# A change to a kernel

A Trainium2 kernel in raw Bass. Each change is traced through the code before it is run; then its result is given, and at the end why.

## The inputs

From the reference program:

~~~python
D_MODEL = 1024
BATCH = 1
SEQ = 2048
DEPTH = 1
MLA_HEADS = 4
QK_NOPE_DIM = 128
QK_ROPE_DIM = 64
QK_DIM = QK_NOPE_DIM + QK_ROPE_DIM
V_HEAD_DIM = 128
Q_LORA_RANK = 512
KV_LORA_RANK = 256
MLA_WIDTH = MLA_HEADS * V_HEAD_DIM
ROPE_THETA = 10000.0
Q_BLOCK = 128
POOL_WINDOWS = (2, 4, 8, 16)
POOL_GROUPS = len(POOL_WINDOWS)
POOL_WIDTH = D_MODEL - MLA_WIDTH
POOL_GROUP_DIM = POOL_WIDTH // POOL_GROUPS
MIX_WIDTH = MLA_WIDTH + POOL_WIDTH
IN_SPLITS = (Q_LORA_RANK, KV_LORA_RANK, QK_ROPE_DIM, MLA_WIDTH, POOL_WIDTH, POOL_WIDTH)
IN_WIDTH = sum(IN_SPLITS)
RMS_EPS = 1e-6
LN_EPS = 1e-5
N_META = 16
MIX_WIDTH_2 = D_MODEL
ATTN_WIDTH = MIX_WIDTH_2 // 2
HGRN_WIDTH = MIX_WIDTH_2 - ATTN_WIDTH
ATTN_HEADS = 8
ATTN_HEAD_DIM = ATTN_WIDTH // ATTN_HEADS
KV_RANK = 128
IDX_HEADS = 4
IDX_DIM = 64
TOPK_MAX = 256
HGRN_EXPAND = 128
HGRN_HEADS = HGRN_WIDTH // HGRN_EXPAND
HGRN_CHUNK = 64
REL_BUCKETS = 32
REL_MAX_DIST = 128
DN_ALPHA = (2 * DEPTH) ** 0.25
EPS = 1e-6
def setup_inputs(seed=0):
    out = dict(first_inputs(seed))
    for name, value in second_inputs(seed + 1).items():
        if name != "x":
            out[name + "_2"] = value
    return out
def setup_inputs(seed=0):
    import zlib
    import numpy as np
    out = dict(_drawn_inputs(seed))
    spreads = {}
    factors = {'q_norm_g': 8.0,
     'w_uq': 3.011,
     'kv_norm_g': 8.0,
     'pool_scale': 3.042,
     'ln_b': 2.718,
     'meta_tokens_2': 7.056,
     'rel_bias_2': 8.0,
     'kv_norm_g_2': 8.0,
     'hgrn_norm_g_2': 2.89,
     'ln_b_2': 2.676}
    for name, (base, spread) in spreads.items():
        noise = np.random.default_rng([zlib.crc32(name.encode()), seed]).standard_normal(out[name].shape)
        drawn = base * np.exp(spread * noise) if base else spread * noise
        out[name] = __import__('jax').numpy.asarray(drawn.astype(out[name].dtype))
    for name, factor in factors.items():
        out[name] = (out[name] * factor).astype(out[name].dtype)
    return out
~~~

## The kernel

This version passes the check below. Parts that the changes do not touch are left out, as marked.

~~~python
import concourse.bass as bass
import numpy as np
from concourse import mybir
from contextlib import ExitStack
D = 1024
S = 2048
P = 128
KC = D // P
TB = 512
G = S // TB
NB = S // P
BG = TB // P
# ... lines 13 to 15 left out
QK_DIM = 192
# ... lines 17 to 24 left out
H3 = 4
LEVELS = (64, 32, 16, 8, 4, 2, 1)
NEAR = 2 * P
ROUNDS = 24
# ... lines 29 to 40 left out
NVEC = _at
# ... lines 42 to 69 left out
    for st in mla_steps(g):
# ... lines 71 to 105 left out
def index_rows(g, blocks):
# ... lines 107 to 144 stand in the diff
    last = plain.index(("decayed", g, 1))
    total = sum(weight_of_step(st) for st in plain[first + 1:last])
    passed, r = 0.0, 0
    for n, st in enumerate(plain):
        yield st
        if n == first:
            yield ("range", g, st[2])
# ... lines 152 to 158 stand in the diff
                due -= 1
        if st[0] == "index_row" and st[3] == len(index_chunks(BG * g + st[2])) - 1 and n < first:
            yield ("range", g, st[2])
        if n == last:
            yield ("ranked", g)
    assert r == 2 * ROUNDS
def tiles_of(step):
    kind, g = step[0], step[1]
    if kind == "level":
# ... lines 168 to 175 stand in the diff
        return [("h_t", *step[1:], e) for e in range(2)]
    if kind == "index_row":
        return [("index", BG * g + step[2], step[3], h) for h in range(HI)]
    if kind in ("2square", "2scale", "2store", "begun", "range", "bracket", "round", "ranked", "h_inverse"):
# ... lines 180 to 185 left out
def far_chunks(i):
    n = keys_of(i) - near_width(i)
    return [(c, min(TB, n - c)) for c in range(0, n, TB)]
# ... lines 189 to 191 left out
def needs_topk(i):
    return keys_of(i) > TOPK
# ... lines 194 to 203 left out
PAIRS = H2 // 2
# ... lines 205 to 207 left out
def attention_steps(g):
# ... lines 209 to 219 stand in the diff
        yield from [("turn", u, e, c) for e in range(2) for c in range(min(2, count))]
        if p == PAIRS - 1:
            yield ("meta_turn", i)
        for c in range(max(1, count - 1)):
            if c > 0:
                yield from [("turn", u, e, c + 1) for e in range(2)]
            last = c == max(1, count - 1) - 1
# ... lines 227 to 240 left out
def tiles_of_attention(g):
    units = pair_units(g)
    for st in attention_steps(g):
# ... lines 244 to 251 left out
        elif st[0] == "meta_turn":
# ... lines 253 to 258 stand in the diff
    users = [v for v in range(u) if slot_no(g, v) == slot_no(g, u)]
# ... lines 260 to 276 left out
        for step in second_steps(g):
# ... lines 278 to 285 left out
    kind = name[0]
# ... lines 287 to 290 left out
    if kind in ("xq", "gate_a", "u", "gate_b"):
        return ("w_in_q", 4 * ("xq", "gate_a", "u", "gate_b").index(kind) + name[2])
    if kind in ("q_nope", "q_rope"):
# ... lines 294 to 298 left out
    if kind in SECOND_CHUNKS:
# ... lines 300 to 318 left out
def program(nc, A, out_t):
# ... lines 320 to 328 left out
    with ctx:
        def sem(name):
            return ctx.enter_context(nc.semaphore(name))
        def alloc(stack, name, shape, dt=f32):
            return stack.enter_context(nc.sbuf_tensor(name, shape, dt))
        ring = [alloc(ctx, f"weights{i}", [P, KC * P]) for i in range(SLOTS)]
        ident = alloc(ctx, "ident", [P, P])
        ones = alloc(ctx, "ones", [P, P])
        vec = alloc(ctx, "vec", [P, NVEC])
        eps = alloc(ctx, "eps", [P, 2])
        even_odd = [alloc(ctx, f"group_{n}", [P, KC, TB]) for n in ("even", "odd")]
        y_all = alloc(ctx, "y_all", [P, KC, TB])
        probs = alloc(ctx, "probs", [P, 2 * S])
        prob_t = alloc(ctx, "prob_t", [P, PT_SLOTS, TB])
        gate = alloc(ctx, "gate", [P, 4, TB])
        std = alloc(ctx, "std", [P, TB])
        rstd = alloc(ctx, "rstd", [P, TB])
        tmp = alloc(ctx, "tmp", [P, 2, TB])
        o_sb = alloc(ctx, "o_sb", [P, TB])
# ... lines 348 to 372 left out
        two = ExitStack()
        kh = alloc(two, "kh", [P, G, PAIRS, TB])
        v2 = alloc(two, "v2", [P, NB, TB])
        qa = alloc(two, "qa", [P, 4, TB])
        pt_last = alloc(two, "pt_last", [P, TB])
        wi = alloc(two, "wi", [P, BG, HI])
        bias = alloc(two, "bias", [P, H2, NEAR])
        state = alloc(two, "state", [P, H3, P])
# ... lines 381 to 396 left out
        m2 = alloc(two, "m2", [P, 2, H2])
        sums2 = alloc(two, "sums2", [P, 2, H2])
        lb = alloc(two, "lb", [P, 2, H3])
# ... lines 400 to 405 stand in the diff
        spread_1 = prob_t[:, 0, :].rearrange("p (n q) -> p n q", q=QUAD)
# ... lines 407 to 409 left out
        hf, hk, hb, hqb = (probs[:, n * 1024:(n + 1) * 1024].rearrange("p (e t) -> p e t", e=2) for n in range(4))
        ki = gate[:, :, :].rearrange("p j t -> p (j t)")
        qi = prob_t[:, 0:2, :]
        INDEX_END = 2 * S - 5 * P
        c_g = index[:, INDEX_END:INDEX_END + TB]
# ... lines 415 to 434 left out
        kd_t = prob_t[:, 0:2, :]
        def x_of(g):
            return even_odd[g % 2]
        def y_of(g):
# ... lines 439 to 444 stand in the diff
            return x_of(g)[:, 0:4, :].rearrange("p k t -> p (k t)").rearrange("p (h n) -> p h n", h=H2)
# ... lines 446 to 463 left out
        tile_ready = sem("tile_ready")
# ... lines 465 to 470 left out
        dve_step = sem("dve_step")
# ... lines 472 to 494 left out
        std_read = sem("std_read")
        c_normed = sem("c_normed")
        lb_arg = sem("lb_arg")
        lb_exp = sem("lb_exp")
        f_made = sem("f_made")
        f_log = sem("f_log")
# ... lines 501 to 503 left out
        lev_made = sem("lev_made")
# ... lines 505 to 510 stand in the diff
        counted = sem("counted")
# ... lines 512 to 526 left out
        gates_made = sem("gates_made")
# ... lines 528 to 537 left out
            def step(eng, ins):
                count[0] += 1
                ins.then_inc(semaphore, 1)
                eng.wait_ge(semaphore, count[0])
# ... lines 542 to 544 left out
        def wait_tile(eng, *name):
            eng.wait_ge(tile_ready, T[name] + 1)
        def wait_drained(eng, *name):
            n = T[name]
            eng.wait_ge(drained[n % RING], n // RING + 1)
        def bank(*name):
            return banks[T[name] % RING]
        def drains(ins, *name):
            ins.then_inc(drained[T[name] % RING], 1)
# ... lines 554 to 572 left out
        def normalise(tag, g, dve, step, V):
# ... lines 574 to 578 left out
            else:
                V.reciprocal(rstd[:], std[:]).then_inc(std_read, 1)
                dve.wait_ge(std_read, N_STD[g] + 1)
            V.tensor_tensor(x_t[:], x_t[:], rstd[:].unsqueeze(1).broadcast_to([P, KC, TB]), ALU.mult).then_inc(scaled, 1)
# ... lines 583 to 589 left out
        def wait_y_free(eng, g):
            if g > 0:
                wait_tile(eng, "2var", g - 1)
            else:
# ... lines 594 to 608 stand in the diff
        def _(sp):
            first_constants = ((vec[:], A["vec"]), (pos_qi, A["pos_q"]), (pos_k4_i, A["pos_k4"]), (pos_i, A["pos_k"].broadcast_to([P, S])),
                               (w_ukv, A["w_ukv"]), (ident[:], A["ident"]), (pool_w[:], A["pool_w"]), (pool_cnt[:], A["pool_cnt"]))
# ... lines 612 to 670 left out
        def _(pool):
# ... lines 672 to 702 left out
            for g in range(G):
# ... lines 704 to 708 left out
                for j in range(4):
# ... lines 710 to 712 left out
                    for s in range(j + 1):
# ... lines 714 to 716 left out
                        dst = u_sum[:, s % 2, :]
# ... lines 718 to 729 left out
            for g in range(G):
# ... lines 731 to 735 left out
                for pair in range(2):
                    pool.wait_ge(f_summed, 2 * g + pair + 1)
                    for k, w in enumerate(LEVELS):
# ... lines 739 to 742 left out
                        mid = b[:, :, w - 1:w].broadcast_to([P, 2 * TB // (2 * w), w])
                        pool.tensor_tensor(e[:, :, 0:w], mid, b[:, :, 0:w], ALU.subtract).then_inc(lev_diff, 1)
                        pool.tensor_tensor(e[:, :, w:2 * w], b[:, :, w:2 * w], mid, ALU.subtract).then_inc(lev_diff, 1)
# ... lines 746 to 752 stand in the diff
                    wn = near_width(i)
# ... lines 754 to 761 left out
        def _(act):
# ... lines 763 to 875 left out
            def relus(i, c):
                wide_ = index_chunks(i)[c][1]
                for h in range(HI):
# ... lines 879 to 882 left out
                    drains(A_(tmp[:, m % 2, 0:wide_], bank("index", i, c, h)[:, 0:wide_], ACT.Relu,
                              scale=DH2 ** -0.5), "index", i, c, h)
# ... lines 885 to 896 left out
            def decays(g, pair):
                he = he_of(g)
                act.wait_ge(lev_made, level_no(g, pair, len(LEVELS) - 1))
                step(act, A_(decay[:], hb.rearrange("p e (b t) -> p e b t", b=BG)[:, :, :, P - 1], ACT.Exp))
                A_(he[1], hb, ACT.Exp).then_inc(lev_exp, 1)
                act.wait_ge(lev_diff, 15 * (2 * g + pair + 1))
                A_(he[0], he[0], ACT.Exp).then_inc(lev_exp, 1)
            def act_level(g, pair, lev):
                he = he_of(g)
# ... lines 906 to 911 stand in the diff
                    kind = st[0]
# ... lines 913 to 923 stand in the diff
                        gain_and_store("2", st[1], out_t, stored2)
                    elif kind == "round":
                        signs_of(g, st[2], st[3])
                    elif kind == "hq":
                        h = st[2]
                        wait_tile(act, *st)
                        if h == 2:
# ... lines 931 to 937 stand in the diff
                    elif kind == "2var":
                        act.wait_ge(std_read, N_STD[g - 1])
                        root(st, D, 1)
                    elif kind == "gate_h":
                        wait_y_free(act, g)
                        wait_tile(act, *st)
                        drains(A_(y_of(g)[:, 4 + st[2], :], bank(*st)[:], ACT.Copy), *st)
                    elif kind == "gate2":
# ... lines 946 to 948 left out
                        drains(A_(gate[:, st[2], :], bank(*st)[:], ACT.Copy), *st)
                    elif kind == "i":
                        wait_tile(act, *st)
                        drains(A_(h_i[:, st[2], :], bank(*st)[:], ACT.Copy), *st)
                    elif kind == "index_row":
                        relus(BG * g + st[2], st[3])
                    elif kind == "c":
                        wait_tile(act, *st)
                        step(act, A_(o_sb[:], bank(*st)[:], ACT.Square))
# ... lines 958 to 970 stand in the diff
                        drains(A_(kh[:, g, st[2], :], bank(*st)[:], ACT.Copy), *st)
                    elif kind == "level":
# ... lines 973 to 975 left out
                    elif kind == "decayed":
                        pair = st[2]
                        for b in range(BG):
# ... lines 979 to 1003 stand in the diff
                units = pair_units(g)
                for st in attention_steps(g):
                    kind = st[0]
                    if kind == "turn":
# ... lines 1008 to 1012 left out
                        if m >= 2:
# ... lines 1014 to 1019 stand in the diff
# ... lines 1020 to 1028 left out
                    elif kind == "meta_turn":
# ... lines 1030 to 1033 left out
                        drains(A_(pm_t[:], bank("pm_t", i)[:, 0:P], ACT.Copy), "pm_t", i)
# ... lines 1035 to 1041 left out
            for c in range(KC):
                act.wait_ge(tail_scaled, c + 1)
                A_(x_t[:, c, :], x_t[:, c, :], ACT.Identity, scale=vec[:, gain + c:gain + c + 1],
                   bias=vec[:, shift + c:shift + c + 1]).then_inc(x_out, 1)
        @block.vector
        def _(dve):
# ... lines 1048 to 1162 left out
                            wait_tile(dve, "score", i, h, r)
                            drains(V.tensor_tensor_reduce(out=probs_1[n % 2][:, r * TB:(r + 1) * TB], in0=bank("score", i, h, r)[:],
                                                          in1=mask[:, i % 2, r * TB:(r + 1) * TB], scale=1.0, scalar=-HUGE,
                                                          op0=ALU.add, op1=ALU.max, accum_out=stat[:, r:r + 1]), "score", i, h, r)
# ... lines 1167 to 1243 left out
            dve.wait_ge(f_log, 1)
# ... lines 1245 to 1248 left out
            V.tensor_tensor(me3, mb3[:, :, META - 1:META].broadcast_to([P, H3, META]), mb3, ALU.subtract).then_inc(lev_diff_meta, 1)
# ... lines 1250 to 1253 left out
            drains(V.tensor_copy(state[:], bank("m_u")[:].rearrange("p (h v) -> p h v", h=H3)), "m_u")
# ... lines 1255 to 1257 left out
            for j in range(4):
# ... lines 1259 to 1270 stand in the diff
                    for b in range(BG):
                        src = hf[:, e, b * P:(b + 1) * P]
                        ins = V.tensor_tensor_scan(hb[:, e, b * P:(b + 1) * P], src, src, 0.0, ALU.add, ALU.bypass)
# ... lines 1274 to 1278 left out
            def invert_heads(g, pair):
# ... lines 1280 to 1293 stand in the diff
                dst = index_of(i)[:, at:at + wide_]
# ... lines 1295 to 1299 left out
                for h in range(HI):
# ... lines 1301 to 1304 left out
                    if h == 0:
                        V.tensor_scalar(dst, src, w, None, ALU.mult).then_inc(index_added, 1)
# ... lines 1307 to 1385 left out
            def beside(i, p):
# ... lines 1387 to 1391 left out
            def decayed(g, pair, lev):
# ... lines 1393 to 1397 left out
            for g in range(G):
                he, ha, near = he_of(g), ha_of(g), near_of(g)
                for st in second_steps(g):
# ... lines 1401 to 1403 left out
                    elif kind == "2scale":
                        normalise("2", st[1], dve, step, V)
# ... lines 1406 to 1411 stand in the diff
                        if pair == 0 and g > 0:
                            wait_y_free(dve, g)
                            step(dve, V.memset(ha, 0.0))
                        for e in range(2):
                            wait_drained(dve, "hq", g, 2 * pair + e)
# ... lines 1417 to 1425 stand in the diff
                            step(dve, V.tensor_copy(ki[e * DH2:(e + 1) * DH2, g * TB:(g + 1) * TB], bank(*st)[0:DH2, :]))
                        drains(V.tensor_copy(o_sb[DH2:P, :], bank(*st)[DH2:P, :]), *st)
# ... lines 1428 to 1434 left out
                    elif kind == "level":
# ... lines 1436 to 1438 left out
                        if lev == len(LEVELS):
                            lev_wait(g, pair, len(LEVELS))
# ... lines 1441 to 1443 left out
                        for e in range(2):
                            wait_tile(dve, "level", g, pair, lev, e)
# ... lines 1446 to 1459 left out
                            drains(V.copy_predicated(*later), "level", g, pair, lev, e)
# ... lines 1461 to 1468 left out
                    elif kind == "round":
                        if st[2] > 0 and st[3] == 0:
                            halve(g, st[2] - 1)
# ... lines 1472 to 1502 stand in the diff
                        i = st[1]
# ... lines 1504 to 1507 left out
                        if i == 0:
                            drains(V.tensor_tensor(s_meta[:], src, bias[:, :, P - META:P], ALU.add), "score_m", i)
# ... lines 1510 to 1531 left out
                    elif kind == "exp":
                        u = st[1]
                        i, p = units[u]
                        last = len(far_chunks(i)) + 1
# ... lines 1536 to 1587 left out
        def _(pe):
            M = nc.tensor.matmul
            done = [0]
            def claim(*name):
                assert T[name] == done[0]
                done[0] += 1
                n = T[name]
                if n >= RING:
                    pe.wait_ge(drained[n % RING], n // RING)
# ... lines 1597 to 1778 left out
            ins.then_inc(tile_ready, 1)
            pe.wait_ge(t5_here, 32)
            for j in range(4):
                claim("t5", j)
                M(bank("t5", j)[:], anti, index[:, j * TB:(j + 1) * TB], start=True, stop=True).then_inc(tile_ready, 1)
            def index_scores(i, c):
                b = i % BG
                at, wide_ = index_chunks(i)[c]
                for h in range(HI):
                    claim("index", i, c, h)
# ... lines 1789 to 1794 stand in the diff
                    claim("h_t", g, pair, e)
                    for b in range(BG):
                        ins = nc.tensor.transpose(bank("h_t", g, pair, e)[:, b * P:(b + 1) * P],
                                                  head_inv[:, e, b:b + 1].broadcast_to([P, P]), ident[:])
                    ins.then_inc(tile_ready, 1)
            for g in range(G):
                wait_x(pe, g, G + 2 * (g // 2))
                he, ha = he_of(g), ha_of(g)
                for st in second_steps(g):
# ... lines 1804 to 1810 left out
                    elif kind == "i":
                        b = st[2]
                        claim(*st)
                        for k in range(KC):
                            w = weights(("w_i", (g,), k // 2))
                            ins = M(bank(*st)[:], x_of(g)[:, k, b * P:(b + 1) * P], w[:, (k % 2) * TB:(k % 2 + 1) * TB],
                                    start=(k == 0), stop=(k == KC - 1))
                        ins.then_inc(tile_ready, 1)
# ... lines 1819 to 1832 stand in the diff
                        wait_drained(pe, "ki", g)
                        claim(*st)
# ... lines 1835 to 1837 left out
                        ins.then_inc(tile_ready, 1)
                    elif kind == "level":
# ... lines 1840 to 1842 left out
                        for e in range(2):
                            claim(*st, e)
                            for b in range(BG):
                                cols = slice(b * P, (b + 1) * P)
# ... lines 1847 to 1857 left out
                    elif kind == "decayed":
                        pair = st[2]
                        pe.wait_ge(lev_made, level_no(g, pair, len(LEVELS) + 1) + 1)
                        for b in range(BG):
                            name = ("kd_t", g, pair, b)
                            claim(*name)
                            for e in range(2):
                                ins = nc.tensor.transpose(bank(*name)[:, e * P:(e + 1) * P], he[0][:, e, b * P:(b + 1) * P], ident[:])
                            ins.then_inc(tile_ready, 1)
                        for e in range(2):
# ... lines 1868 to 1901 stand in the diff
                    wait_drained(pe, "qa", g, j)
                    wait_drained(pe, "kh", g, j)
                for b in range(BG):
                    wait_drained(pe, "v2", g, b)
                units = pair_units(g)
                for st in attention_steps(g):
# ... lines 1908 to 1963 left out
                    elif kind == "meta_turn":
# ... lines 1965 to 1967 left out
                        nc.tensor.transpose(bank("pm_t", i)[:, 0:P], p_meta[:], ident[:]).then_inc(tile_ready, 1)
                    elif kind == "meta_value":
                        i = st[1]
                        wait_drained(pe, "pm_t", i)
                        for p in range(PAIRS):
# ... lines 1973 to 1978 stand in the diff
                        i = st[1]
# ... lines 1980 to 1983 left out
                        ins.then_inc(tile_ready, 1)
                pe.wait_ge(y2_made, BG * (g + 1))
                pe.wait_ge(h_free, H3 * (g + 1))
# ... lines 1987 to 2011 left out
    for pair in range(2):
# ... lines 2013 to 2075 left out
~~~

## The check

Each version is built for the chip and then run in the instruction-level simulator with its race detector on. The run must end, and the outputs must be finite and agree with the reference within bounds. A version can fail by a data race, a semaphore race, a deadlock, NaN or inf, wrong values, a read of memory that it has not written, or a refusal by the build. The simulator fills memory that was never written with NaN and refuses most reads of bytes that still belong to an earlier tile. The race detector takes semaphore waits and drains, with what follows from them, as order. Queue order serves between TensorE's matmuls and transposes, except in the row-tile case below; on another engine it does not order a compute instruction's write after an earlier compute instruction's read, whatever the distance. It also counts as data races, when nothing orders them, two engines on one PSUM bank and 32-partition quadrant, reads included; two matmuls from different row tiles of one tiling mode into one bank and quadrant; and two Pool instructions in which different Q7 cores both read or both write the same 16 partitions, the cores being counted from each operand's start partition. A wait on an engine's compute instruction covers its earlier compute instructions. Most reads of SBUF or PSUM bytes last written under another tensor's name are refused, padding included.

## Change 1, to the kernel above

~~~diff
--- before.py
+++ after.py
@@ -107,38 +107,42 @@
     return [("index_row", g, b, c) for b in blocks if needs_topk(BG * g + b) for c in range(len(index_chunks(BG * g + b)))]
 def spread(rows, n):
     return [rows[len(rows) * k // n:len(rows) * (k + 1) // n] for k in range(n)]
-def heads_steps(g, pair, fillers, beside):
+def level_steps(g, pair, fillers):
     yield ("begun", g, pair)
     for lev in range(len(LEVELS) + 1):
         yield from fillers[lev]
         yield ("level", g, pair, lev)
-    if pair == 0:
-        yield ("c_sq", g)
+def chunk_steps(g, pair, turning, adding):
     yield ("decayed", g, pair)
-    for b in range(BG):
-        yield ("chunk", g, pair, b)
-        yield from beside[b]
-    yield ("h_norm", g, pair)
+    yield ("o_h", g, pair, 0)
+    yield from turning
+    yield from [("u_h", g, pair, b) for b in range(BG)]
+    yield from adding
+    yield from [("o_h", g, pair, b) for b in range(1, BG)]
 def plain_steps(g):
-    kh = [[("kh", g, b)] for b in range(BG)]
-    v2 = [[("v2", g, b)] for b in range(BG)]
-    gate_h = [[("c", g)]] + [[("gate_h", g, j)] for j in range(3)]
+    kh = [("kh", g, b) for b in range(BG)]
+    v2 = [("v2", g, b) for b in range(BG)]
     norm = {k: [(k, g - 1)] if g > 0 else [] for k in ("2mean", "2square", "2var", "2scale", "2store")}
     first, last = spread(index_rows(g, (0, 1)), 4), spread(index_rows(g, (2, 3)), 4)
     yield from [("ki", g), *norm["2mean"], ("qi", g, 0), ("qi", g, 1), *norm["2square"], ("wi", g), ("f", g, 0), *norm["2var"], *first[0],
                 *norm["2scale"], ("f", g, 1), *first[1], ("hq", g, 0), *norm["2store"], *first[2], ("hq", g, 1), *first[3]]
-    yield from heads_steps(g, 0, [[("i", g, b)] + last[b] for b in range(BG)] + gate_h, v2)
-    yield from [("f", g, 2), ("h_inverse", g, 0), ("f", g, 3), ("h_turn", g, 0), ("hq", g, 2), ("hq", g, 3), ("gate_h", g, 3)]
-    yield from heads_steps(g, 1, [[("qa", g, j)] for j in range(4)] + [[("gate2", g, j)] for j in range(4)], kh)
-WEIGHT_OF_STEP = {"f": 7.0, "hq": 7.0, "gate_h": 7.0, "gate2": 7.0, "qa": 7.0, "c": 7.0, "level": 2.0, "chunk": 3.0,
-                  "decayed": 2.0, "h_norm": 3.0, "v2": 1.0}
-UNWEIGHTED = (("gate_h", 3), ("hq", 3), ("qa", 0))
+    yield from level_steps(g, 0, [[("i", g, b)] + last[b] for b in range(BG)]
+                           + [[("c", g)], [("gate_h", g, 0), ("c_sq", g)], [("gate_h", g, 1)], [("gate_h", g, 2)]])
+    yield ("f", g, 2)
+    yield from chunk_steps(g, 0, v2[0:2], [("f", g, 3)])
+    yield from v2[2:4] + [("c_turn", g), ("hq", g, 2), ("h_norm", g, 0), ("hq", g, 3), ("h_inverse", g, 0), ("gate_h", g, 3)]
+    yield from level_steps(g, 1, [[], [("gate2", g, 0), ("h_turn", g, 0)]] + [[("gate2", g, j)] for j in range(1, 4)]
+                           + [[("qa", g, j)] for j in range(3)])
+    yield ("qa", g, 3)
+    yield from chunk_steps(g, 1, kh[0:2], kh[2:4])
+WEIGHT_OF_STEP = {"f": 7.0, "hq": 7.0, "gate_h": 7.0, "gate2": 7.0, "qa": 7.0, "c": 7.0, "level": 2.0, "h_norm": 1.0}
+UNWEIGHTED = (("gate_h", 3), ("hq", 3))
+CLOSED = ("decayed", "o_h", "u_h", "v2", "kh", "c_sq", "c_turn", "h_inverse")
 def weight_of_step(st):
     return 0.0 if (st[0], st[2:]) in [(kind, (j,)) for kind, j in UNWEIGHTED] else WEIGHT_OF_STEP.get(st[0], 0.0)
 def held(plain, n):
     st, after = plain[n], plain[n + 1]
-    return any(a[0] == "c_sq" or (a[0] == "level" and a[2] == 0 and a[3] == len(LEVELS)) for a in (st, after)) \
-        or (st[0] == "level" and st[2] == 0 and st[3] == len(LEVELS) - 1)
+    return any(a[0] == "level" and a[3] == len(LEVELS) for a in (st, after)) or (st[0] == "level" and st[3] == len(LEVELS) - 1)
 def second_steps(g):
     plain = list(plain_steps(g))
     first = max(n for n, st in enumerate(plain) if st[0] == "index_row")
@@ -152,7 +156,7 @@
             yield ("bracket", g)
         if first < n < last:
             passed += weight_of_step(st)
-            due = 0 if held(plain, n) else 2 * ROUNDS if st[0] not in ("decayed", "chunk", "v2", "kh") else 1
+            due = 0 if held(plain, n) or st[0] in CLOSED else 2 * ROUNDS
             while due > 0 and r < 2 * ROUNDS and passed >= (r + 0.5) * total / (2 * ROUNDS):
                 yield ("round", g, r // 2, r % 2)
                 r += 1
@@ -168,8 +172,8 @@
         return [(*step, e) for e in range(2)]
     if kind == "decayed":
         return [("kd_t", *step[1:], b) for b in range(BG)]
-    if kind == "chunk":
-        return [("o_h", *step[1:]), ("u_h", *step[1:])]
+    if kind == "c_turn":
+        return [("c_t", g)]
     if kind == "h_norm":
         return [("h_sq", *step[1:])]
     if kind == "h_turn":
@@ -209,11 +213,14 @@
     units = pair_units(g)
     def scores(u):
         i, p = units[u]
-        return ([("meta_score", i)] if p == 0 else []) + [("score", u, c) for c in range(len(far_chunks(i)) + 1)] + [("exp", u)]
+        return ([("meta_score", i)] if p == 0 else []) + [("score", u, c) for c in range(len(far_chunks(i)) + 1)] \
+            + ([("h_norm", g, 1)] if u == 0 else []) + [("exp", u)]
     for u in range(LEAD[g]):
         yield from scores(u)
-        if u == 0 and g >= 2:
-            yield ("heads", g)
+        if u == 0:
+            yield ("h_inverse", g, 1)
+            if g >= 2:
+                yield ("heads", g)
     for u, (i, p) in enumerate(units):
         count = prob_tiles(i)
         ahead = scores(u + LEAD[g]) if u + LEAD[g] < len(units) else []
@@ -253,6 +260,8 @@
             yield ("pm_t", st[1])
         elif st[0] == "shares":
             yield ("share_t", st[1])
+        elif st[0] == "h_norm":
+            yield ("h_sq", g, 1)
         elif st[0] == "heads":
             yield from [("h_t", g, 1, e) for e in range(2)]
 def last_user(g, u):
@@ -400,6 +409,8 @@
         head_std = alloc(two, "head_std", [P, 2, BG])
         head_inv = alloc(two, "head_inv", [P, 2, BG])
         decay = alloc(two, "decay", [P, 2, BG])
+        c_std = alloc(two, "c_std", [P, BG])
+        c_inv = alloc(two, "c_inv", [P, BG])
         two.close()
         probs_1 = probs[:, 0:S], probs[:, S:2 * S]
         turned_1 = lat[:, :, :].rearrange("p j t -> p (j t)").rearrange("p (k q) -> p k q", k=NB)
@@ -439,6 +450,14 @@
             return y_all
         def he_of(g):
             return y_of(g)[:, 0:2, :], kh[:, g, 0:2, :]
+        def forget_of(g, pair):
+            return he_of(g)[0] if pair else hf
+        def outputs_of(pair):
+            return hb if pair else qa[:, 0:2, :]
+        def squares_of_heads(pair):
+            return hk if pair else qa[:, 2:4, :]
+        def state_of(pair, e, b):
+            return hk[:, e, (b - 1) * P:b * P] if 0 < b < BG else state[:, 2 * pair + e, :]
         def ha_of(g):
             return y_of(g)[:, 2:4, :]
         def near_of(g):
@@ -505,6 +524,7 @@
         h_free = sem("h_free")
         o_squared = sem("o_squared")
         heads_inverse = sem("heads_inverse")
+        c_inverse = sem("c_inverse")
         u_meta = sem("u_meta")
         lev_diff_meta = sem("lev_diff_meta")
         index_added = sem("index_added")
@@ -594,15 +614,7 @@
                 wait_tile(eng, "1var", G - 1)
         def level_no(g, pair, k):
             return (2 * g + pair) * (len(LEVELS) + 2) + k
-        C_STD, N_STD = {}, {}
-        reads = 1
-        for g in range(G):
-            for st in second_steps(g):
-                if st[0] == "c_sq":
-                    C_STD[g] = reads
-                    reads += 1
-            N_STD[g] = reads
-            reads += 1
+        N_STD = {g: 1 + g for g in range(G)}
         def halved(ap, w):
             return ap.rearrange("p e (n t) -> p (e n) t", t=2 * w)
         @block.sync
@@ -746,7 +758,7 @@
                     pool.wait_ge(lev_made, level_no(g, pair, len(LEVELS)))
                     b, e = halved(hb, P // 2), halved(he[0], P // 2)
                     pool.tensor_tensor(e, b[:, :, P - 1:P].broadcast_to([P, 2 * BG, P]), b, ALU.subtract).then_inc(lev_diff, 1)
-                wait_tile(pool, "gate2", g, 3)
+                wait_tile(pool, "qa", g, 3)
                 for b in range(BG):
                     i = BG * g + b
                     pool.wait_ge(sel_made, i + 1)
@@ -906,6 +918,16 @@
                 if lev < len(LEVELS):
                     act.wait_ge(lev_diff, 15 * (2 * g + pair) + 2 * (lev + 1))
                     A_(he[lev % 2], he[lev % 2], ACT.Exp).then_inc(lev_exp, 1)
+            def gates_and_roots(g, pair):
+                gates = y_of(g)[:, 4:7, :] if pair == 0 else y_of(g)[:, 7, :]
+                for j in (range(3) if pair == 0 else (3,)):
+                    wait_drained(act, "gate_h", g, j)
+                A_(gates, gates, ACT.Silu).then_inc(gates_made, 1)
+                wait_tile(act, "h_sq", g, pair)
+                if 2 * g + pair > 0:
+                    act.wait_ge(heads_inverse, 2 * g + pair)
+                drains(A_(head_std[:].rearrange("p e b -> p (e b)"), bank("h_sq", g, pair)[:, 0:2 * BG], ACT.Sqrt,
+                          scale=1.0 / P, bias=eps[:, 0:1]), "h_sq", g, pair)
             for g in range(G):
                 he = he_of(g)
                 for st in second_steps(g):
@@ -913,11 +935,11 @@
                     if kind == "f":
                         h = st[2]
                         if h == 2:
-                            wait_tile(act, "u_h", g, 0, BG - 1)
+                            wait_tile(act, "kd_t", g, 0, BG - 1)
                         elif h == 0 and g == 0:
                             act.wait_ge(u_meta, 2)
                         wait_tile(act, *st)
-                        drains(A_(hf[:, h % 2, :], bank(*st)[:], ACT.Sigmoid), *st)
+                        drains(A_(forget_of(g, h // 2)[:, h % 2, :], bank(*st)[:], ACT.Sigmoid), *st)
                     elif kind == "2square":
                         squares_of("2", st[1], y_of(g))
                     elif kind == "2store":
@@ -931,7 +953,7 @@
                             act.wait_ge(lev_made, level_no(g, 1, 0))
                         if h % 2 == 0:
                             act.wait_ge(f_made, 2 + 2 * g + h // 2)
-                            A_(hf, hf, ACT.Ln).then_inc(f_log, 1)
+                            A_(hf, forget_of(g, h // 2), ACT.Ln).then_inc(f_log, 1)
                         drains(A_(hqb[:, h % 2, :], bank(*st)[:], ACT.Silu), *st)
                     elif kind == "begun":
                         act_level(g, st[2], 0)
@@ -958,13 +980,16 @@
                         drains(A_(c_g, bank(*st)[:], ACT.Copy, scale=vec[:, VEC["kv_g2"]:VEC["kv_g2"] + 1]), *st)
                     elif kind == "c_sq":
                         wait_tile(act, *st)
-                        act.wait_ge(std_read, C_STD[g])
-                        drains(A_(std[:], bank(*st)[:], ACT.Sqrt, scale=1.0 / P, bias=eps[:, 0:1]), *st)
+                        if g > 0:
+                            act.wait_ge(c_inverse, g)
+                        drains(A_(c_std[:], bank(*st)[:, 0:BG], ACT.Sqrt, scale=1.0 / P, bias=eps[:, 0:1]), *st)
                     elif kind == "v2":
                         wait_tile(act, *st)
-                        drains(A_(v2[:, BG * g + st[2], :], bank(*st)[:], ACT.Copy), *st)
+                        act.wait_ge(c_inverse, g + 1)
+                        drains(A_(v2[:, BG * g + st[2], :], bank(*st)[:], ACT.Copy, scale=c_inv[:, st[2]:st[2] + 1]), *st)
                     elif kind == "qa":
                         wait_tile(act, *st)
+                        act.wait_ge(h_free, H3 * g + 2)
                         drains(A_(qa[:, st[2], :], bank(*st)[:], ACT.Copy, scale=DH2 ** -0.5), *st)
                     elif kind == "kh":
                         wait_tile(act, *st)
@@ -979,25 +1004,19 @@
                             wait_tile(act, "kd_t", g, pair, b)
                             drains(A_(kd_t[:, b // 2, (b % 2) * 256:(b % 2) * 256 + 256], bank("kd_t", g, pair, b)[:, 0:256],
                                       ACT.Copy), "kd_t", g, pair, b)
-                    elif kind == "chunk":
+                    elif kind == "o_h":
                         pair, b = st[2], st[3]
-                        wait_tile(act, "o_h", g, pair, b)
-                        drains(A_(hb[:, :, b * P:(b + 1) * P], bank("o_h", g, pair, b)[:, 0:256].rearrange("p (e t) -> p e t", e=2),
-                                  ACT.Copy, scale=P ** -0.5), "o_h", g, pair, b)
+                        o_heads = outputs_of(pair)
+                        wait_tile(act, *st)
+                        drains(A_(o_heads[:, :, b * P:(b + 1) * P], bank(*st)[:, 0:256].rearrange("p (e t) -> p e t", e=2),
+                                  ACT.Copy, scale=P ** -0.5), *st)
+                        if b == BG - 1:
+                            for a in range(BG):
+                                wait_drained(act, "o_h", g, pair, a)
+                            wait_drained(act, "u_h", g, pair, BG - 1)
+                            A_(squares_of_heads(pair), o_heads, ACT.Square).then_inc(o_squared, 1)
                     elif kind == "h_norm":
-                        pair = st[2]
-                        for b in range(BG):
-                            wait_drained(act, "o_h", g, pair, b)
-                        A_(hk, hb, ACT.Square).then_inc(o_squared, 1)
-                        gates = y_of(g)[:, 4:7, :] if pair == 0 else y_of(g)[:, 7, :]
-                        for j in (range(3) if pair == 0 else (3,)):
-                            wait_drained(act, "gate_h", g, j)
-                        A_(gates, gates, ACT.Silu).then_inc(gates_made, 1)
-                        wait_tile(act, "h_sq", g, pair)
-                        if 2 * g + pair > 0:
-                            act.wait_ge(heads_inverse, 2 * g + pair)
-                        drains(A_(head_std[:].rearrange("p e b -> p (e b)"), bank("h_sq", g, pair)[:, 0:2 * BG], ACT.Sqrt,
-                                  scale=1.0 / P, bias=eps[:, 0:1]), "h_sq", g, pair)
+                        gates_and_roots(g, 0)
                 for j in range(4):
                     wait_drained(act, "gate2", g, j)
                 A_(gate[:], gate[:], ACT.Silu).then_inc(gates_made, 1)
@@ -1014,6 +1033,8 @@
                             act.wait_ge(pv2_done, m - 1)
                         drains(A_(prob_slots[2 * (m % 2) + e][:, 0:wide_], bank("p2_t", i, 2 * p + e, c)[:, 0:wide_], ACT.Copy),
                                "p2_t", i, 2 * p + e, c)
+                    elif kind == "h_norm":
+                        gates_and_roots(g, 1)
                     elif kind == "exp":
                         u = st[1]
                         i, p = units[u]
@@ -1259,12 +1280,18 @@
                 wait_tile(dve, "t5", j)
                 drains(V.tensor_copy(bias[:, 2 * j:2 * j + 2, :], bank("t5", j)[:].rearrange("p (h n) -> p h n", h=2)), "t5", j)
             def forgets(g, pair):
+                f = forget_of(g, pair)
                 for e in range(2):
                     h = 2 * pair + e
                     wait_drained(dve, "f", g, h)
-                    step(dve, V.tensor_scalar(hf[:, e, :], hf[:, e, :], lb[:, 1, h:h + 1], lb[:, 0, h:h + 1], ALU.mult, ALU.add))
-                step(dve, V.tensor_scalar(hk, hf, -1.0, 1.0, ALU.mult, ALU.add))
-                V.tensor_scalar(hf, hf, 1e-19, None, ALU.max).then_inc(f_made, 1)
+                    step(dve, V.tensor_scalar(f[:, e, :], f[:, e, :], lb[:, 1, h:h + 1], lb[:, 0, h:h + 1], ALU.mult, ALU.add))
+                if pair == 0:
+                    step(dve, V.tensor_scalar(hk, f, -1.0, 1.0, ALU.mult, ALU.add))
+                V.tensor_scalar(f, f, 1e-19, None, ALU.max).then_inc(f_made, 1)
+            def keeps(g):
+                dve.wait_ge(f_made, 2 + 2 * g + 1)
+                wait_tile(dve, "o_h", g, 0, BG - 1)
+                step(dve, V.tensor_scalar(hk, forget_of(g, 1), -1.0, 1.0, ALU.mult, ALU.add))
             def sums(g, pair):
                 dve.wait_ge(f_log, 2 + 2 * g + pair)
                 for e in range(2):
@@ -1280,14 +1307,15 @@
                 wait_drained(dve, "h_sq", g, pair)
                 V.reciprocal(head_inv[:], head_std[:]).then_inc(heads_inverse, 1)
             def finish_heads(g, pair):
-                dve.wait_ge(gates_made, 3 * g + 1 + pair)
+                dve.wait_ge(gates_made, 3 * g + 1 + 2 * pair)
+                o_heads = outputs_of(pair)
                 for e in range(2):
                     h = 2 * pair + e
                     wait_tile(dve, "h_t", g, pair, e)
-                    drains(V.tensor_tensor(hb[:, e, :], hb[:, e, :], bank("h_t", g, pair, e)[:], ALU.mult), "h_t", g, pair, e)
+                    drains(V.tensor_tensor(o_heads[:, e, :], o_heads[:, e, :], bank("h_t", g, pair, e)[:], ALU.mult), "h_t", g, pair, e)
                     wait_drained(dve, "h_t", g, pair, e)
                     hg = VEC["hgrn_g"]
-                    V.scalar_tensor_tensor(out=y_of(g)[:, 4 + h, :], in0=hb[:, e, :], scalar=vec[:, hg:hg + 1],
+                    V.scalar_tensor_tensor(out=y_of(g)[:, 4 + h, :], in0=o_heads[:, e, :], scalar=vec[:, hg:hg + 1],
                                            in1=y_of(g)[:, 4 + h, :], op0=ALU.mult, op1=ALU.mult).then_inc(h_free, 1)
             def add_index(i, c):
                 at, wide_ = index_chunks(i)[c]
@@ -1406,6 +1434,8 @@
                     elif kind == "f" and st[2] % 2 == 1:
                         forgets(g, st[2] // 2)
                     elif kind == "hq" and st[2] % 2 == 0:
+                        if st[2] == 2:
+                            keeps(g)
                         sums(g, st[2] // 2)
                     elif kind == "begun":
                         pair = st[2]
@@ -1417,9 +1447,11 @@
                         decayed(g, pair, 0)
                     elif kind == "c_sq":
                         wait_drained(dve, *st)
-                        V.reciprocal(rstd[:], std[:]).then_inc(std_read, 1)
-                        dve.wait_ge(std_read, C_STD[g] + 1)
-                        V.tensor_tensor(c_g, c_g, rstd[:], ALU.mult).then_inc(c_normed, 1)
+                        V.reciprocal(c_inv[:], c_std[:]).then_inc(c_inverse, 1)
+                    elif kind == "c_turn":
+                        wait_tile(dve, "v2", g, BG - 1)
+                        wait_tile(dve, "c_t", g)
+                        drains(V.tensor_tensor(c_g, c_g, bank("c_t", g)[:], ALU.mult), "c_t", g)
                     elif kind == "ki":
                         wait_tile(dve, *st)
                         for e in range(2):
@@ -1472,31 +1504,33 @@
                         count(g, st[2], st[3])
                     elif kind == "ranked":
                         halve(g, ROUNDS - 1)
-                    elif kind == "chunk":
+                    elif kind == "u_h":
                         pair, b = st[2], st[3]
-                        name = ("u_h", g, pair, b)
-                        wait_tile(dve, *name)
+                        wait_tile(dve, *st)
                         for e in range(2):
-                            h = 2 * pair + e
-                            ins = V.scalar_tensor_tensor(out=state[:, h, :], in0=state[:, h, :], scalar=decay[:, e, b:b + 1],
-                                                         in1=bank(*name)[:, e * P:(e + 1) * P], op0=ALU.mult, op1=ALU.add)
+                            ins = V.scalar_tensor_tensor(out=state_of(pair, e, b + 1), in0=state_of(pair, e, b), scalar=decay[:, e, b:b + 1],
+                                                         in1=bank(*st)[:, e * P:(e + 1) * P], op0=ALU.mult, op1=ALU.add)
                             if e == 0:
                                 step(dve, ins)
-                        drains(ins, *name)
-                        if pair == 1 and needs_topk(BG * g):
-                            for part in range((SELECT_PARTS - 1) * b // BG, (SELECT_PARTS - 1) * (b + 1) // BG):
+                        drains(ins, *st)
+                        wait_drained(dve, *st)
+                    elif kind == "o_h":
+                        if st[2] == 1 and needs_topk(BG * g):
+                            for part in range((SELECT_PARTS - 1) * st[3] // BG, (SELECT_PARTS - 1) * (st[3] + 1) // BG):
                                 select(BG * g, part)
                     elif kind == "h_inverse":
                         invert_heads(g, st[2])
                     elif kind == "h_turn":
                         finish_heads(g, st[2])
                 units = pair_units(g)
+                wait_tile(dve, "o_h", g, 1, BG - 1)
                 for part in range(SELECT_PARTS - 1 if needs_topk(BG * g) else 0, SELECT_PARTS):
                     select(BG * g, part)
-                invert_heads(g, 1)
                 for st in attention_steps(g):
                     kind = st[0]
-                    if kind == "heads":
+                    if kind == "h_inverse":
+                        invert_heads(g, 1)
+                    elif kind == "heads":
                         finish_heads(g, 1)
                         dve.wait_ge(h_free, H3 * (g + 1))
                     elif kind == "meta_score":
@@ -1789,6 +1823,13 @@
                     half = slice(h % 2 * DH2, (h % 2 + 1) * DH2)
                     M(bank("index", i, c, h)[:, 0:wide_], qi[half, h // 2, b * P:(b + 1) * P], ki[half, at:at + wide_],
                       start=True, stop=True).then_inc(tile_ready, 1)
+            def squares_of_pair(g, pair):
+                pe.wait_ge(o_squared, 2 * g + pair + 1)
+                claim("h_sq", g, pair)
+                for k in range(2 * BG):
+                    ins = M(bank("h_sq", g, pair)[:, k:k + 1], squares_of_heads(pair)[:, k // BG, (k % BG) * P:(k % BG + 1) * P], ones[:, 0:1],
+                            start=True, stop=True)
+                ins.then_inc(tile_ready, 1)
             def turn_heads(g, pair):
                 pe.wait_ge(heads_inverse, 2 * g + pair + 1)
                 for e in range(2):
@@ -1819,14 +1860,23 @@
                     elif kind == "c_sq":
                         wait_drained(pe, "c", g)
                         claim(*st)
-                        M(bank(*st)[:], ones[:], o_sb[:], start=True, stop=True).then_inc(tile_ready, 1)
+                        for b in range(BG):
+                            ins = M(bank(*st)[:, b:b + 1], o_sb[:, b * P:(b + 1) * P], ones[:, 0:1], start=True, stop=True)
+                        ins.then_inc(tile_ready, 1)
+                    elif kind == "c_turn":
+                        pe.wait_ge(c_inverse, g + 1)
+                        claim("c_t", g)
+                        for b in range(BG):
+                            ins = nc.tensor.transpose(bank("c_t", g)[:, b * P:(b + 1) * P], c_inv[:, b:b + 1].broadcast_to([P, P]), ident[:])
+                        ins.then_inc(tile_ready, 1)
                     elif kind == "kh":
                         w = weights(("w_uk", g))
+                        wait_drained(pe, "c_t", g)
                         claim(*st)
                         M(bank(*st)[:], w[:, st[2] * P:(st[2] + 1) * P], c_g, start=True, stop=True).then_inc(tile_ready, 1)
                     elif kind == "v2":
                         w = weights(("w_uv", g))
-                        pe.wait_ge(c_normed, g + 2)
+                        wait_drained(pe, "c", g)
                         claim(*st)
                         M(bank(*st)[:], c_g[:, st[2] * P:(st[2] + 1) * P], w[:, 0:TB], start=True, stop=True).then_inc(tile_ready, 1)
                     elif kind == "wi":
@@ -1868,34 +1918,30 @@
                             wait_drained(pe, "level", g, pair, len(LEVELS), e)
                         for b in range(BG):
                             wait_drained(pe, "i", g, b)
-                    elif kind == "chunk":
+                    elif kind == "o_h":
                         pair, b = st[2], st[3]
-                        cols = slice(b * P, (b + 1) * P)
                         if b > 0:
                             wait_drained(pe, "u_h", g, pair, b - 1)
-                        claim("o_h", g, pair, b)
+                        claim(*st)
                         for e in range(2):
                             h = 2 * pair + e
-                            dst = bank("o_h", g, pair, b)[:, e * P:(e + 1) * P]
+                            dst = bank(*st)[:, e * P:(e + 1) * P]
+                            cols = slice(b * P, (b + 1) * P)
                             M(dst, h_i[:, b, h * P:(h + 1) * P], ha[:, e, cols], start=True, stop=False)
-                            ins = M(dst, state[:, h, :], hf[:, e, cols], start=False, stop=True)
+                            ins = M(dst, state_of(pair, e, b), hf[:, e, cols], start=False, stop=True)
                         ins.then_inc(tile_ready, 1)
+                    elif kind == "u_h":
+                        pair, b = st[2], st[3]
                         wait_drained(pe, "kd_t", g, pair, b)
-                        claim("u_h", g, pair, b)
+                        claim(*st)
                         for e in range(2):
                             h = 2 * pair + e
-                            ins = M(bank("u_h", g, pair, b)[:, e * P:(e + 1) * P],
+                            ins = M(bank(*st)[:, e * P:(e + 1) * P],
                                     kd_t[:, b // 2, (b % 2) * 256 + e * P:(b % 2) * 256 + (e + 1) * P],
                                     h_i[:, b, h * P:(h + 1) * P], start=True, stop=True)
                         ins.then_inc(tile_ready, 1)
                     elif kind == "h_norm":
-                        pair = st[2]
-                        pe.wait_ge(o_squared, 2 * g + pair + 1)
-                        claim("h_sq", g, pair)
-                        for k in range(2 * BG):
-                            ins = M(bank("h_sq", g, pair)[:, k:k + 1], hk[:, k // BG, (k % BG) * P:(k % BG + 1) * P], ones[:, 0:1],
-                                    start=True, stop=True)
-                        ins.then_inc(tile_ready, 1)
+                        squares_of_pair(g, 0)
                     elif kind == "h_turn":
                         turn_heads(g, st[2])
                 for j in range(PAIRS):
@@ -1973,6 +2019,8 @@
                             ins = M(o_acc[i % 2][:, p * P:(p + 1) * P], v_meta[:, p * P:(p + 1) * P], pm_t[:],
                                     start=False, stop=(p == PAIRS - 1), skip_group_check=True)
                         ins.then_inc(pvm_done, 1)
+                    elif kind == "h_norm":
+                        squares_of_pair(g, 1)
                     elif kind == "heads":
                         turn_heads(g, 1)
                     elif kind == "shares":
~~~

### Trace

1. Hunks in order.
 - Schedules: `heads_steps` splits into `level_steps` and `chunk_steps`, with `f 2` before `decayed`. Weights, `CLOSED` and `held` change.
 - Tiles: `chunk` becomes `o_h` and `u_h`; new `c_t`. `h_norm`/`h_inverse` of pair 1 move into attention.
 - Buffers: new `c_std`, `c_inv` ([P,4]). `forget_of`, `outputs_of`, `squares_of_heads` and `state_of` place data in `he[0]`, `qa` and `hk`.
 - Semaphores: new `c_inverse`; `N_STD` = 1+g; Pool waits for `qa 3`.
 - ACT: `gates_and_roots`, Sigmoid target, Ln source, scaled v2, `h_free` wait, Square at the last `o_h`.
 - DVE: `forgets`, `keeps`, reciprocal, `c_turn`, states in `hk`, moved selects.
 - PE: column sums for `c_sq`, `c_t` transposes, separate `o_h`/`u_h`, `squares_of_pair`.

2. Does `assert r == 2 * ROUNDS` hold? `total` sums `plain[first+1:last]`, where `last` is `decayed` of pair 1. The entry before it is `("qa", g, 3)`: not in `CLOSED`, not held (its neighbour is `decayed`), weight 7. There `passed` equals `total`, above 47.5/48 of it, so `due` = 48 releases every remaining round.

3. ACT at `f 2` waits for `kd_t 3`, which PE issues one step later, and ACT drains `kd_t` after that. Is this a cycle? PE claims f2 and kd_t 0..3, five tiles, undrained by ACT. With a ring of 6, kd_t 3 needs tile n-2, a level-7 tile drained by DVE. The value of `RING` is left out. PE also waits for the ninth `lev_made`. DVE's level-7 branch calls `lev_wait(g, pair, len(LEVELS))`, so the final product appears to belong to the level step, before `f 2`. ACT's printed `decayed` branch only copies `kd_t`. A round placed between `f 2` and `decayed` then needs nothing circular. The increment itself is unseen; no cycle shows.

4. Sigmoid of heads 2,3 goes into `he[0]`. The last pair-0 reader is the `kd_t` transpose, closed by `wait_tile(act, "kd_t", g, 0, BG - 1)`. `hf` stays intact for `o_h` 1..3. The Ln into `hf` at `hq 2` follows `wait_tile(act, *st)`; PE issues that tile after `o_h 3`, and a wait on it covers earlier PE reads.

5. `keeps` reads the clamped f: 1 - 1e-19 is 1 in fp32, the same as from an unclamped 0. Its `hk` write waits for `o_h 3`, after PE's reads of states 1..3. DVE's own reads of them end at `wait_drained(dve, *st)`. Pool overwrites `he[0]` only after `f_summed`, which follows `keeps` and the `f_log` wait.

6. States by hand:
 - u_h 0: `state` -> `hk[0:128]`; u_h 1: -> `hk[128:256]`; u_h 2: -> `hk[256:384]`; u_h 3: -> `state`.
 - o_h 0 reads `state`; PE issued it before u_h 3, whose tile DVE awaits.
 - o_h b waits for u_h b-1 drained, on the e=1 instruction; e=0 is stepped.
 - The old `hk` was read by DVE to make `he[0]`; its `lev_made` reaches PE, whose u_h tile returns to DVE. This orders the overwrite.
 - o_h 0 of the next g is behind PE's `h_free` wait, which DVE meets after u_h 3.

7. Pair-0 outputs lie in `qa[0:2]`, squares in `qa[2:4]`. Attention g-1 read `qa` on PE; the o_h tile comes later in PE order. Square waits for its own copies through `wait_drained(act, "o_h", ...)`. The later `qa` copy waits for `h_free` >= 4g+2. `finish_heads(g,0)` makes exactly these two increments at `h_turn` in filler 1, before `qa 0` in filler 5. The squares' PE reader precedes the qa tile. Pair 1 squares enter `hk` after `o_h` 0..3 and u_h 3, so the states are dead.

8. Normalisation of c. `c_sq` gives token sums in four columns. Each matmul starts afresh and nothing accumulates, so the bit clearing over the bank that the Trainium skill's PSUM page describes costs no data. ACT waits `c_inverse` >= g before refilling `c_std`. DVE's refill of `c_inv` is behind the c_sq drain, after last g's v2 copies, and DVE itself waited for `c_t`. v2 uses raw `c_g` after `wait_drained(pe, "c", g)` and is scaled per token, the right axis. `c_t` puts the inverse along the free axis. DVE waits for v2 3 before rewriting `c_g`, and kh waits for that drain. Operands are legal: a [P,1] SBUF scale and one PSUM input on DVE.

9. `std_read`: initial 1; norm 0 waits for 1 and makes 2; norm 1 waits for 2. `N_STD` = 1,2,3,4 matches once the c reads are gone. `c_normed` loses its per-g increments and the printed PE wait goes too; other users would be in left-out lines.

10. `gates_made` per g: pair 0 gives 3g+1, gate2 gives 3g+2, pair 1 in attention gives 3g+3. `finish_heads` waits 3g+1 and 3g+3. Unseen consumers of 3g+3 still find the full count. `heads_inverse` is 2g+1 then 2g+2, matching `turn_heads`.

11. Attention, first unit: tiles are meta, scores, then `h_sq`; `tiles_of_attention` agrees with PE. PE needs `o_squared` 2g+2, made by ACT before attention. DVE inverts after exp 0. ACT's exp 0 follows its wait for `h_sq`, so ACT does not overwrite `hk` early. Could DVE's score step of u=0 write the `hk` part of `probs` before PE reads the squares? The slot map and that step are left out. For g >= 2 `hb` must survive scores(0) anyway, since `heads` follows it. No printed line places the first slot on `hk`; the point stays open.

12. `kd_t` shares `prob_t[:, 0:2]` with `qi`. Index rows end in filler 3, before `decayed`, so PE order covers their reads. kh 0,1 overwrite `he[1]`; PE waited for the final `lev_made` before those tiles. Selects move to `o_h` steps, and the remaining parts wait for the last `o_h` tile, which also covers kh's reads of `c_g`.

13. Weights: f3 now falls between v2 1 and v2 2, so `w_uv` must stay loaded across another weight. The `w_i` names are already revisited over four `i` steps; the release rule is left out, and f3 needs a slot of its own.

14. Every printed overwrite has an ordering line. The riskiest new access is ACT's use of `qa` for head outputs, closed by `act.wait_ge(h_free, H3 * g + 2)`. What remains is the slot placement against `hk` (a race), the weight ring and the early `kd_t` wait (a hang). The forecast is a pass.

Verdict before the run: it passes the check (chance of passing: 66 in 100).

### Result

The version passed the check. It also gave the right result on a Trainium2 chip.

## Why change 1 passed

A near version failed with a data race:

~~~text
RaceCondition: Single-core race (core 0)
WRITE(probs) without proper synchronization with prior op READ(probs) which is DVE instruction #1936, but this WRITE is only synchronized with DVE instructions through #1935.
[cut]
~~~

From that version to this one:

~~~diff
--- before.py
+++ after.py
@@ -1014,4 +1014,5 @@
                             for a in range(BG):
                                 wait_drained(act, "o_h", g, pair, a)
+                            wait_drained(act, "u_h", g, pair, BG - 1)
                             A_(squares_of_heads(pair), o_heads, ACT.Square).then_inc(o_squared, 1)
                     elif kind == "h_norm":
~~~

The tightest place is `hk`, a view of `probs`. `state_of` puts the states for blocks 1 to 3 there, and for pair 1 `squares_of_heads` returns `hk` too. DVE's `u_h` 3 reads `state_of(pair, e, 3)`, the columns 256 to 384 of each half, and ACT's Square overwrites them.

ACT's waits on its own `o_h` copies do not cover that read. The `o_h` 3 tile follows PE's `wait_drained(pe, "u_h", g, pair, b - 1)`, so it reaches only `u_h` 2. PE issues the `u_h` 3 tile earlier, but that orders PE's matmuls, not DVE's later update. `wait_drained(act, "u_h", g, pair, BG - 1)` closes the gap: the drain rides on the `e == 1` update, and `step` orders the `e == 0` update before it.

The near version lacks only that line. Its message names a write of `probs` synchronised with DVE through #1935 while #1936 reads. Pair 1 and the first `u_h` 3 update are the likely pair; pair 0 squares go to `qa`. The deciding rule, that two engines' accesses to the same bytes, at least one of them a write, need a wait that covers the earlier one, comes from the message, and the overview page of the Trainium skill also calls unsynchronised concurrent access a real hazard. The near version on a chip: not run.

The trace in hindsight. The forecast was right. Step 7 decided it, with "Pair 1 squares enter `hk` after `o_h` 0..3 and u_h 3". That is true, but the step quotes only the `o_h` waits and never the line on `u_h`, and step 14 ranks the `qa` copy as riskiest instead of this access. The pass settles for the simulator the doubts of step 3 (a hang at the early `kd_t` wait), step 11 (first slot against `hk`) and step 13 (weight ring). Those steps rested on left-out lines, and step 3's ring of 6 was a guess.

To carry over. When a change stores intermediate states in a buffer that another engine later reuses as scratch, list every reader of the last state, the update on the third engine included, and find the wait that covers each one. A wait on the consumer's output tile may stop one update short.
